# A change to a kernel

A Trainium2 kernel in raw Bass for eight cores. Each change is traced through the code before it is run; then its result is given, and at the end why.

## The inputs

From the reference program:

~~~python
D_MODEL = 1024
BATCH = 2
SEQ = 8192
DEPTH = 1
GRID_W = 64
CTX_LEN = 256
HEAD_DIM = 64
N_Q_HEADS = 8
N_KV_HEADS = 2
GQA_GROUP = N_Q_HEADS // N_KV_HEADS
WINDOW = 128
BLOCK = 128
ROPE_BASE = 10000.0
ROPE_PAIRS = HEAD_DIM // 4
N_GMLP_GROUPS = 8
GMLP_GROUP_DIM = 64
GMLP_WIDTH = N_GMLP_GROUPS * GMLP_GROUP_DIM
CHUNK = 128
FFN_HIDDEN = ((8 * D_MODEL // 3 + 255) // 256) * 256
Q_W = N_Q_HEADS * HEAD_DIM
KV_W = N_KV_HEADS * HEAD_DIM
IN_SPLITS = (Q_W, Q_W + KV_W, Q_W + 2 * KV_W, Q_W + 2 * KV_W + GMLP_WIDTH,
             Q_W + 2 * KV_W + 2 * GMLP_WIDTH, Q_W + 2 * KV_W + 2 * GMLP_WIDTH + D_MODEL)
IN_W = Q_W + 2 * KV_W + 2 * GMLP_WIDTH + 2 * D_MODEL
LN_EPS = 1e-5
NEG_INF = -1e30
DEEPNORM_ALPHA = (2 * DEPTH) ** 0.25
DEEPNORM_BETA = (8 * DEPTH) ** -0.25
kernel_name = 'hybrid_window_gqa_gmlp_dit_block'
def setup_inputs(seed: int = 0) -> dict:
    key = jax.random.key(seed)
    ks = jax.random.split(key, 21)
    f32 = jnp.float32
    def nrm(k, shape, s):
        return jax.random.normal(k, shape, f32) * s
    return {
        'x': nrm(ks[0], (BATCH, SEQ, D_MODEL), 1.0),
        'c': nrm(ks[1], (BATCH, D_MODEL), 1.0),
        'ctx': nrm(ks[2], (BATCH, CTX_LEN, D_MODEL), 1.0),
        'c_ctx': nrm(ks[3], (D_MODEL,), 1.0),
        'w_ada': nrm(ks[4], (DEPTH, D_MODEL, 6 * D_MODEL), 0.5 * D_MODEL ** -0.5),
        'b_ada': nrm(ks[5], (DEPTH, 6 * D_MODEL), 0.02),
        'w_in': nrm(ks[6], (DEPTH, D_MODEL, IN_W), D_MODEL ** -0.5),
        'attn_sink': nrm(ks[7], (DEPTH, N_Q_HEADS), 0.5),
        'gmlp_ln_g': 1.0 + nrm(ks[8], (DEPTH, GMLP_WIDTH), 0.02),
        'gmlp_ln_b': nrm(ks[9], (DEPTH, GMLP_WIDTH), 0.02),
        'w_spatial': nrm(ks[10], (DEPTH, N_GMLP_GROUPS, CHUNK, CHUNK), CHUNK ** -0.5),
        'b_spatial': 1.0 + nrm(ks[11], (DEPTH, N_GMLP_GROUPS, CHUNK), 0.02),
        'w_branch_a': nrm(ks[12], (DEPTH, Q_W, D_MODEL), Q_W ** -0.5),
        'w_branch_b': nrm(ks[13], (DEPTH, GMLP_WIDTH, D_MODEL), GMLP_WIDTH ** -0.5),
        'w_out': nrm(ks[14], (DEPTH, D_MODEL, D_MODEL), DEEPNORM_BETA * D_MODEL ** -0.5),
        'ln1_g': 1.0 + nrm(ks[15], (DEPTH, D_MODEL), 0.02),
        'ln1_b': nrm(ks[16], (DEPTH, D_MODEL), 0.02),
        'w_ffn_in': nrm(ks[17], (DEPTH, D_MODEL, 2 * FFN_HIDDEN), D_MODEL ** -0.5),
        'w_ffn_out': nrm(ks[18], (DEPTH, FFN_HIDDEN, D_MODEL), DEEPNORM_BETA * FFN_HIDDEN ** -0.5),
        'ln2_g': 1.0 + nrm(ks[19], (DEPTH, D_MODEL), 0.02),
        'ln2_b': nrm(ks[20], (DEPTH, D_MODEL), 0.02),
    }
~~~

## The kernel

This version passes the check below. Parts that the changes do not touch are left out, as marked.

~~~python
import numpy as np
from contextlib import ExitStack
import concourse.bass as bass
import concourse.mybir as mybir
from concourse.bass_utils import run_bass_kernel_spmd
F32 = mybir.dt.float32
BF16 = mybir.dt.bfloat16
AF = mybir.ActivationFunctionType
ALU = mybir.AluOpType
NCORES = 8
D = 1024
T = 2048
NT = 16
TH = 2304
NTH = 18
CTX = 256
FFH = 2816
NF = 22
FG = 2
NR = NF // FG
ALPHA = 2.0 ** 0.25
EPS = 1e-5
SEQ = 8192
KB = 1024
ARENA_BYTES = 207 * KB
CELL = 32
BANK = 2048
# ... lines 28 to 31 left out
    def __init__(self):
        self.calls = []
    def __getattr__(self, name):
        def f(*a, **kw):
            self.calls.append((name, a, kw))
            return self
        return f
class Graph:
    ENG = ('pe', 'act', 'dve', 'pool', 'sp')
    ENGINES = 16.0
    MARGIN = 2.0
    PEMARGIN = 0.2
    XMARGIN = 0.15
    def __init__(self):
        self.ops = []
        self.cells = {}
    @staticmethod
    def is_ap(x):
        return hasattr(x, 'ap') and hasattr(x, 'offset') and hasattr(x, 'tensor')
# ... lines 51 to 76 left out
    def free(ap):
        n = 1
        for s, k in list(ap.ap)[1:]:
            n *= int(k)
        return n
# ... lines 82 to 156 left out
        def dep(i, hard):
            if i is not None and i != o.id:
                deps[i] = deps.get(i, False) or hard
# ... lines 160 to 218 left out
        def nxt(e):
            t = free[e]
            while pend[e] and pend[e][0][0] <= t:
                r, p, i = heapq.heappop(pend[e])
                heapq.heappush(avail[e], (p, i))
            if avail[e]:
                return t
            if pend[e]:
                return pend[e][0][0]
            return None
        queues = {'sp': [], 'pool': []}
        now = [0.0]
        def release(i, t_dma):
            for s in ops[i].succ:
                q = ops[s]
                if q.deps[i] and t_dma is not None:
                    q.ready = max(q.ready, t_dma + (self.MARGIN if q.eng != 'sp' else 0.0))
                elif not q.deps[i] and t_dma is None:
                    q.ready = max(q.ready, free[ops[i].eng])
                else:
                    continue
                q.npred -= 1
                if q.npred == 0:
                    heapq.heappush(pend[q.eng], (q.ready, q.prio, q.id))
        def dma_next():
            heads = [q[0] for q in queues.values() if q]
            act = [h for h in heads if h[0] <= now[0] + 1e-9]
            ev = [h[0] for h in heads if h[0] > now[0] + 1e-9]
            if act:
                ev.append(now[0] + min(h[1] for h in act) * sum(h[3] for h in act) / self.ENGINES)
            return min(ev) if ev else None
# ... lines 250 to 302 left out
    def emit(self, nc, es):
# ... lines 304 to 323 left out
        for o in seq:
            e = o.eng
            w = []
            for d in sorted(o.deps, key=lambda d: -ops[d].pos):
                p = ops[d]
                if p.dma:
                    if not o.deps[d] or kdma[e] >> bits[p.id] & 1:
                        continue
                else:
                    if not o.deps[d] or know[e][p.eng] >= p.pos:
                        continue
                w.append(p)
                p.need = True
                for x in self.ENG:
                    know[e][x] = max(know[e][x], p.vc[x])
                kdma[e] |= p.vdma
            waits[o.id] = w
            o.vc = dict(know[e])
            o.vdma = kdma[e]
            if o.dma:
                bits[o.id] = ndma
                for k, last in enumerate(sem_last):
                    if last.eng == e and kdma[e] >> bits[last.id] & 1:
                        o.sem = k
                        o.semval = last.semval + 16
                        sem_last[k] = o
                        break
                else:
                    o.sem = len(sem_last)
                    o.semval = 16
                    sem_last.append(o)
                o.vdma |= 1 << ndma
                ndma += 1
            else:
                o.vc[e] = max(o.vc[e], o.pos)
        for e in self.ENG:
            n = 0
            for o in order[e]:
                if not o.dma and o.need:
                    n += 1
                    o.tick = n
        sems = {e: es.enter_context(nc.semaphore("s_" + e)) for e in self.ENG}
        dsems = [es.enter_context(nc.semaphore("d_%d" % k)) for k in range(len(sem_last))]
        block = es.enter_context(nc.Block())
        reg = {'pe': block.tensor, 'act': block.scalar, 'dve': block.vector, 'pool': block.gpsimd, 'sp': block.sync}
        last = {e: None for e in self.ENG}
        for e in self.ENG:
            def body(engine, items=order[e], e=e):
                for o in items:
                    for p in waits[o.id]:
                        if p.dma:
                            engine.wait_ge(dsems[p.sem], p.semval)
                        else:
                            engine.wait_ge(sems[p.eng], p.tick)
                    ins = o.fn(engine)
                    o.last = ins.ins.name
                    if o.dma:
                        ins.then_inc(dsems[o.sem], 16)
                    elif o.need:
                        ins.then_inc(sems[e], 1)
                if e == 'sp':
                    for o in self.finals:
                        engine.wait_ge(dsems[o.sem], o.semval)
            reg[e](body)
def build_nc(debug_stop=None):
    nc = bass.Bass("TRN2", target_bir_lowering=False)
    es = ExitStack()
    G = Graph()
    def din(name, shape):
        return nc.dram_tensor(name, list(shape), F32, kind="ExternalInput").ap()
    xh = din("xh", [TH, D])
    ctxb = din("ctxb", [CTX, D])
    cvec_d = din("cvec", [128, 16])
    wada_d = din("wada", [24, 128, 8 * 256])
    badac_d = din("badac", [128, 128])
    badag_d = din("badag", [128, 16])
    wqk_d = din("wqk", [5, 128, 8 * 128])
    wu_d = din("wu", [4, 128, 8 * 128])
    wv_d = din("wv", [128, 8 * 128])
    wvb_d = din("wvb", [128, 8 * 512])
    wc1_d = din("wc1", [8, 128, 24 * 128])
    wout_d = din("wout", [128, 8 * 1024])
    wst_d = din("wst", [128, 8 * 128])
    bsbc_d = din("bsbc", [128, 512])
    wff1_d = din("wff1", [NR, 128, FG, 8 * 256])
    wff2_d = din("wff2", [NR, 128, FG * 1024])
    ropec_d = din("ropec", [128, TH])
    ropes_d = din("ropes", [128, TH])
    masks_d = din("masks", [128, 4 * 128])
    ident_d = din("ident", [128, 128])
    perm_d = din("perm", [128, 128])
    esink_d = din("esink", [128, 8])
    glgc_d = din("glgc", [128, 8])
    ln1g_d = din("ln1g", [128, D])
    ln1b_d = din("ln1b", [128, D])
    ln2g_d = din("ln2g", [128, D])
    ln2b_d = din("ln2b", [128, D])
    out_d = nc.dram_tensor("out", [T, D], F32, kind="ExternalOutput").ap()
    gate_d = [nc.dram_tensor("gate%d" % i, [1, D], F32, kind="Internal").ap() for i in range(2)]
    arena = es.enter_context(nc.sbuf_tensor("arena", [128, ARENA_BYTES // 2], BF16))
    psum = es.enter_context(nc.psum_tensor("psum", [128, 4096], F32))
    def at(kib, dtype, *shape):
        off = int(kib * KB)
        esz = 4 if dtype == F32 else 2
        n = int(np.prod(shape))
        assert off % 32 == 0 and off + n * esz <= ARENA_BYTES, (off, n * esz)
        a = arena[:, off // 2: off // 2 + n * esz // 2]
        if dtype == F32:
            a = a.bitcast(F32)
        if len(shape) == 2:
            a = a.rearrange('p (a b) -> p a b', a=shape[0])
        elif len(shape) == 3:
            a = a.rearrange('p (a b c) -> p a b c', a=shape[0], b=shape[1])
        elif len(shape) == 4:
            a = a.rearrange('p (a b c d) -> p a b c d', a=shape[0], b=shape[1], c=shape[2])
        return a
    def bk(i, n=1):
        return psum[:, i * 512:(i + n) * 512]
    def bkb(i):
        return psum[:, i * 512:(i + 1) * 512].bitcast(BF16)
    def flat(a):
        return a.rearrange('p a b -> p (a b)') if len(a.shape) == 3 else a
    cst = [0]
    def const(dtype, *shape):
        esz = 4 if dtype == F32 else 2
        off = cst[0]
        cst[0] += (int(np.prod(shape)) * esz + 31) // 32 * 32
        return at(off / KB, dtype, *shape)
    ident = const(BF16, 128)
    perm = const(BF16, 128)
    masks = const(BF16, 4, 128)
    esink = const(F32, 8)
    esk = const(F32, 8)
    modc = const(F32, 4, 4, 8)
    badac = const(F32, 4, 4, 8)
    cvec = const(F32, 16)
    sc = const(BF16, 16)
    glgc = const(F32, 8)
    badag = at(206, F32, 2, 8)
    gcol = at(206.0625, F32, 2, 8)
    bias2 = const(F32, 4, 128)
    g2bc = const(F32, 1024)
    neghalf = const(F32, 8)
    NST = 12
    stt = const(F32, NST, 16)
    mvr = const(F32, NST, 8)
    dens = const(F32, 2, 2, 8)
    assert cst[0] <= 10 * KB, cst[0]
    hT = at(10, BF16, 8, TH)
    h2T = hT[:, :, 0:T]
    qT = yaT = at(46, BF16, 4, 4, 512)
    guT = ybT = at(62, BF16, 4, 4, 512)
    xmid = [at(78 + 4 * t, F32, D) for t in range(NT)]
    merged = [at(94, BF16, 8, 8, 128), at(126, BF16, 8, 8, 128)]
    kT = at(120, BF16, TH)
    kcT = at(124.5, BF16, CTX)
    vaug = at(125, BF16, NTH, 2, 66)
    vcaug = at(129.75, BF16, 2, 2, 66)
    vnp = [at(102, BF16, 8, 512), at(131, BF16, 8, 512)]
    wst = at(139, BF16, 8, 128)
    ones = at(141, BF16, 64)
    wada0 = [at(46 + 4 * i, BF16, 8, 256) for i in range(8)]
    xr = [at(x, F32, D) for x in (78, 82, 86, 90, 102, 106, 131, 135)]
    def xslot(n):
        return xr[n if n < 8 else n % 4]
    wada1 = [at(98, BF16, 8, 256), at(88, BF16, 8, 256)]
    xnb = [at(x, BF16, D) for x in (110, 112, 94, 96)]
    gvb = [at(114 + 2 * i, F32, 512) for i in range(3)]
    wqk = at(142, BF16, 5, 8, 128)
    wv = at(152, BF16, 8, 128)
    wu = at(154, BF16, 4, 8, 128)
    wvb = at(162, BF16, 8, 512)
    hcT = at(170, BF16, 8, CTX)
    ropec = at(174, F32, TH)
    ropes = at(183, F32, TH)
    qraw = [at(192 + i, BF16, 512) for i in range(2)]
    rt = [at(194 + 4 * i, F32, 2, 512) for i in range(2)]
    g1bc = at(202, F32, 1024)
    wada1b = [at(194, BF16, 8, 256), at(88, BF16, 8, 256)]
    PT = [at(78, BF16, 5, 8, 128), at(110, BF16, 5, 8, 128)]
    sbt = [at(166, F32, 512), at(172, F32, 512)]
    yatm = [at(168 + i, BF16, 512) for i in range(3)]
    wc1 = [at(x, BF16, 24, 128) for x in (154, 160, 142, 182, 188)]
    th = [at(150, F32, 2, 512), at(174, F32, 2, 512), at(178, F32, 2, 512)]
    woutb = at(182, BF16, 8, 1024)
    wstage = at(198, F32, 1024)
    xr2 = [at(46, F32, D), at(62, F32, D)]
    ln1g = at(50, F32, D)
    ln1b = at(66, F32, D)
    xnb2 = [at(166 + 2 * i, BF16, D) for i in range(2)]
    w1 = [at(x, BF16, FG, 8, 256) for x in (198, 142, 158)]
    w2 = [at(x, BF16, FG, 1024) for x in (54, 58, 70, 74, 46)]
    w2st = [at(170, F32, 512), at(180, F32, 512)]
    sgb = [at(172 + 2 * i, F32, 512) for i in range(2)]
    actb = [at(x, BF16, FG, 1024) for x in (176, 150, 154, 50, 62, 66)]
    y0 = [at(182 + 4 * i, F32, D) for i in range(2)]
    junk = at(190, F32, D)
    ln2b = at(166, F32, D)
    ln2g = at(194, F32, D)
    spq = []
    def load(dst, src, queued=False, **kw):
        if queued and spq:
            kw['order'] = spq[-1:]
        o = G.op('sp', lambda e: e.dma_start(out=dst, in_=src), **kw)
        if queued:
            spq.append(o)
        return o
    fifo = []
    def cast_load(dst, src, queued=False, **kw):
        if queued and fifo:
            kw['order'] = list(kw.get('order', ())) + fifo[-1:]
        o = G.op('pool', lambda e: e.dma_start(out=dst, in_=src, max_dma_last_dim=4096), **kw)
        if queued:
            fifo.append(o)
        return o
    def turn_dma(dst, src):
        return G.op('sp', lambda e: e.dma_start_transpose(out=dst, in_=src))
    def mm(out, pairs, part=4):
        n = len(pairs)
        for i0 in range(0, n, part):
            def f(e, i0=i0):
                for i in range(i0, min(i0 + part, n)):
                    r = e.matmul(out, lhsT=pairs[i][0], rhs=pairs[i][1], start=(i == 0), stop=(i == n - 1))
                return r
            o = G.op('pe', f)
        return o
    st_i = [0]
    def stats(src, n, both=False):
        s = st_i[0] % NST
        st_i[0] += 1
        st, mv = stt[:, s], mvr[:, s]
        for i in range(n // 512):
            G.op('dve', lambda e, i=i: e.bn_stats(out=st[:, 6 * i:6 * i + 6], in_=src[:, 512 * i:512 * i + 512]))
        G.op('dve', lambda e: e.bn_aggr(out=mv[:, 0:2], in_=st[:, 0:6 * (n // 512)]))
        G.op('dve', lambda e: e.tensor_scalar(out=mv[:, 2:3], in0=mv[:, 1:2], scalar1=EPS, scalar2=None, op0=ALU.add))
        G.op('dve', lambda e: e.tensor_scalar(out=mv[:, 5:6], in0=mv[:, 0:1], scalar1=-1.0, scalar2=None, op0=ALU.mult))
        G.op('pool', lambda e: e.tensor_tensor(out=mv[:, 3:4], in0=mv[:, 2:3], in1=neghalf[:, 0:1], op=ALU.pow))
        if both:
            G.op('pool', lambda e: e.tensor_scalar(out=mv[:, 4:5], in0=mv[:, 5:6], scalar1=mv[:, 3:4], scalar2=1.0,
                                                   op0=ALU.mult, op1=ALU.mult))
            return mv[:, 3:4], mv[:, 4:5]
        return mv[:, 3:4], mv[:, 5:6]
    class Banks:
        def __init__(self, *b):
            self.b, self.i = b, 0
        def __call__(self):
            self.i += 1
            return self.b[(self.i - 1) % len(self.b)]
    def col_block(h, w, bank):
        kind, q = {0: 0, 1: 1, 3: 2, 4: 3}[h // 4], h % 4
        pm = bk(bank)[:, 0:4]
        def f(e):
            for s in range(2):
                for k in range(8):
                    r = e.matmul(pm[:, 2 * s:2 * s + 2], lhsT=w[:, k, s * 128:(s + 1) * 128], rhs=sc[:, k:16:8],
                                 start=(k == 0), stop=(k == 7))
            return r
        G.op('pe', f, dur=16 * 0.055)
        dst, ba = modc[:, kind, q, 0:4], badac[:, kind, q, 0:4]
        if kind in (1, 3):
            G.op('dve', lambda e: e.scalar_tensor_tensor(out=dst, in0=pm, scalar=1.0, in1=ba, op0=ALU.add, op1=ALU.add))
        else:
            G.op('dve', lambda e: e.tensor_tensor(out=dst, in0=pm, in1=ba, op=ALU.add))
    def gate_block(h, w, bank):
        which, q = (0, h - 8) if h < 12 else (1, h - 20)
        pm = bk(bank)[:, 0:4]
        def f(e):
            for s in range(2):
                for k in range(8):
                    r = e.matmul(pm[:, 2 * s:2 * s + 2], lhsT=w[:, k, s * 128:(s + 1) * 128], rhs=sc[:, k:16:8],
                                 start=(k == 0), stop=(k == 7))
            return r
        G.op('pe', f, dur=16 * 0.055)
        col = gcol[:, which]
        G.op('dve', lambda e: e.tensor_tensor(out=col[:, 2 * q:2 * q + 2], in0=pm[:, 0:4:2],
                                              in1=badag[:, which, 2 * q:2 * q + 2], op=ALU.add))
        if q < 3:
            return
        if which == 0:
            G.op('dve', lambda e: e.tensor_scalar(out=col, in0=col, scalar1=0.5, scalar2=None, op0=ALU.mult))
        row = gate_d[which]
        load(row.rearrange('a (p c) -> (a p) c', c=8), col)
        load((g2bc if which else g1bc), row.to_broadcast([128, D]))
    def mcol(kind, chunk, which):
        i = (chunk % 2) * 2 + which
        return modc[:, kind, chunk // 2, i:i + 1]
    tiles = [('x', i) for i in range(NTH)] + [('c', i) for i in range(2)]
    def x_load(n, **kw):
        kind, ti = tiles[n]
        src = (ctxb if kind == 'c' else xh)[ti * 128:(ti + 1) * 128, :]
        if 4 <= n < 8:
            return cast_load(xslot(n), src, queued=True, **kw)
        return load(xslot(n), src, queued=True, **kw)
    nx = [0]
    def a1_norm(first, n):
        xs = []
        for i in range(n):
            src, dst = xslot(first + i), xnb[nx[0] % 4]
            nx[0] += 1
            rstd, mu = stats(src, 1024)
            G.op('pool', lambda e, src=src, dst=dst, rstd=rstd, mu=mu: e.tensor_scalar(
                out=dst, in0=src, scalar1=mu, scalar2=rstd, op0=ALU.add, op1=ALU.mult))
            xs.append(dst)
        return xs
    def a1_turn(xs, c, bank):
        n = len(xs)
        pt = bk(bank)[:, 0:128 * n]
        def f(e):
            for i in range(n):
                r = e.matmul(pt[:, i * 128:(i + 1) * 128], lhsT=xs[i][:, c * 128:(c + 1) * 128], rhs=ident,
                             start=True, stop=True)
            return r
        G.op('pe', f, dur=n * 0.058)
        return pt
    def a1_mod(first, n, c, pt, dve):
        kind, ti = tiles[first]
        which = 0 if kind == 'x' else 1
        dst = (hcT if which else hT)[:, c, ti * 128:ti * 128 + 128 * n]
        sc_, sh_ = mcol(1, c, which), mcol(0, c, which)
        if not dve:
            G.op('act', lambda e: e.activation(out=dst, in_=pt, func=AF.Identity, scale=sc_, bias=sh_))
        else:
            G.op('dve', lambda e: e.tensor_scalar(out=dst, in0=pt, scalar1=sc_, scalar2=sh_, op0=ALU.mult, op1=ALU.add))
    def a1(first, n, banks, split=False):
        xs = a1_norm(first, n)
        for c in range(8):
            a1_mod(first, n, c, a1_turn(xs, c, banks()), split and c % 2 == 1)
    qk_i = [0]
    def qk_unit(m, hcol, n, dst, banks, pbanks):
        pq = bk(banks())[:, 0:n]
        mm(pq, [(wqk[:, m, k, :], hT[:, k, hcol:hcol + n]) for k in range(8)])
        qk_turn(pq, hcol, n, dst, pbanks)
    def qk_turn(pq, hcol, n, dst, pbanks):
        ps = bk(pbanks())[:, 0:n]
        r = qk_i[0] % 2
        qk_i[0] += 1
        qr = qraw[r][:, 0:n]
        a, b_ = rt[r][:, 0, 0:n], rt[r][:, 1, 0:n]
        G.op('act', lambda e: e.activation(out=qr, in_=pq, func=AF.Copy))
        G.op('pe', lambda e: e.matmul(ps, lhsT=perm, rhs=qr, start=True, stop=True))
        G.op('dve', lambda e: e.tensor_tensor(out=a, in0=pq, in1=ropec[:, hcol:hcol + n], op=ALU.mult))
        G.op('dve', lambda e: e.tensor_tensor(out=b_, in0=ps, in1=ropes[:, hcol:hcol + n], op=ALU.mult))
        G.op('pool', lambda e: e.tensor_tensor(out=dst, in0=a, in1=b_, op=ALU.add))
    def k_unit(g, banks, pbanks=None):
        n = 512 if g < 4 else 256
        qk_unit(4, g * 512, n, kT[:, g * 512:g * 512 + n], banks, pbanks or banks)
    def q_unit(m, g, banks, pbanks=None):
        qk_unit(m, g * 512, 512, qT[:, g, m, :], banks, pbanks or banks)
    def v_unit(n, banks):
        kind, ti = tiles[n]
        src = hT if kind == 'x' else hcT
        dst = (vaug if kind == 'x' else vcaug)[:, ti, :, 0:64]
        pv = bk(banks())[:, 0:128]
        mm(pv, [(src[:, k, ti * 128:(ti + 1) * 128], wv[:, k, :]) for k in range(8)], 8)
        G.op('act', lambda e: e.activation(out=dst, in_=pv.rearrange('p (a b) -> p a b', a=2), func=AF.Copy))
    def kc_unit(banks):
        pq = bk(banks())[:, 0:CTX]
        mm(pq, [(wqk[:, 4, k, :], hcT[:, k, :]) for k in range(8)])
        G.op('act', lambda e: e.activation(out=kcT, in_=pq, func=AF.Copy))
    gelus = []
    def u_unit(m, g, banks):
        pq = bk(banks())
        mm(pq, [(wu[:, m, k, :], hT[:, k, g * 512:(g + 1) * 512]) for k in range(8)])
        u_gelu(pq, m, g)
    def u_gelu(pq, m, g):
        gelus.append(G.op('act', lambda e: e.activation(out=guT[:, g, m, :], in_=pq, func=AF.Gelu_apprx_tanh)))
    def vn(t):
        return vnp[t // 8][:, t % 8]
    def vb_unit(t, banks):
        pq = bk(banks())
        mm(pq, [(hT[:, k, t * 128:(t + 1) * 128], wvb[:, k, :]) for k in range(8)])
        gv = gvb[t % 3]
        gelus.append(G.op('act', lambda e: e.activation(out=gv, in_=pq, func=AF.Gelu_apprx_tanh)))
        rstd, mu = stats(gv, 512)
        G.op('pool', lambda e: e.tensor_scalar(out=vn(t), in0=gv, scalar1=mu, scalar2=rstd, op0=ALU.add, op1=ALU.mult))
    att_i = [0]
    bk_qk = Banks(0, 2)
    bk_misc = Banks(5)
    def att(j):
        g, tt = j // 4, slice((j % 4) * 128, (j % 4 + 1) * 128)
        P = PT[j % 2]
# ... lines 705 to 707 left out
        for s in (0, 2, 1, 3, 4):
            b0 = bk_qk()
            ks = srcs[s][0]
            def f(e, b0=b0, ks=ks):
                for kv in range(2):
                    i = e.matmul(bk(b0 + kv), lhsT=ks[kv * 64:(kv + 1) * 64, :], rhs=qT[kv * 64:(kv + 1) * 64, g, :, tt],
                                 start=True, stop=True)
                return i
# ... lines 716 to 718 left out
            if s in (0, 2):
                mi = (0 if j == 0 else 1) if s == 0 else (3 if j == NT - 1 else 2)
                G.op('dve', lambda e, s=s, mi=mi: e.tensor_tensor(
                    out=P[:, s], in0=P[:, s], in1=masks[:, mi:mi + 1, :].to_broadcast([128, 8, 128]), op=ALU.mult))
        pf = bk(bk_misc())
        def f(e):
            for c in range(4):
                for gi in range(2):
                    i = e.matmul(pf[gi * 64:(gi + 1) * 64, c * 128:(c + 1) * 128],
                                 lhsT=vn(j)[:, (2 * c + gi) * 64:(2 * c + gi + 1) * 64], rhs=wst[:, 2 * c + gi, :],
                                 start=True, stop=True)
            return i
# ... lines 731 to 741 left out
            def f(e, kv=kv):
                for h in range(4):
                    for s in range(5):
                        i = e.matmul(ob[:, h, 0:65], lhsT=P[:, s, kv * 4 + h, :], rhs=srcs[s][1][:, kv, 0:65],
                                     start=(s == 0), stop=(s == 4))
                return i
# ... lines 748 to 755 left out
        if j in (3,):
            pt = bkb(bk_misc())
            def f(e):
                for c in range(4):
                    i = e.transpose(pt[:, c * 128:(c + 1) * 128], ya[:, c * 128:(c + 1) * 128], ident)
                return i
# ... lines 762 to 767 left out
    def c1_slot(i):
        return wc1[i if i < 5 else (i - 5) % 3]
    def c1_load(i):
        cast_load(flat(c1_slot(i)), wc1_d[i % 8])
    def c1_unit(i, g, banks):
        w = c1_slot(i)
        m = i % 8
        t2 = th[c1_i[0] % 3]
        c1_i[0] += 1
        ht = slice(g * 512, (g + 1) * 512)
        for x in range(2):
            pg = bk(banks())
            mm(pg, [(w[:, 8 + 8 * x + k, :], hT[:, k, ht]) for k in range(8)])
            G.op('act', lambda e, x=x, pg=pg: e.activation(out=t2[:, x], in_=pg, func=AF.Tanh, scale=0.5))
        for x, y in enumerate((yaT, ybT)):
            pa = bk(banks())
            mm(pa, [(w[:, 4 * x + k, :], y[:, g, k, :]) for k in range(4)])
            G.op('dve', lambda e, x=x, pa=pa: e.scalar_tensor_tensor(out=t2[:, x], in0=t2[:, x], scalar=1.0, in1=pa,
                                                                     op0=ALU.add, op1=ALU.mult))
        dst = merged[g // 2][:, 4 * (g % 2):4 * (g % 2) + 4, m, :]
        G.op('pool', lambda e: e.tensor_tensor(
            out=dst, in0=t2[:, 0].rearrange('p (a b) -> p a b', a=4),
            in1=t2[:, 1].rearrange('p (a b) -> p a b', a=4), op=ALU.add))
    def wout_step(k):
        load(wstage, wout_d[:, k * 1024:(k + 1) * 1024])
        G.op('pool', lambda e: e.tensor_tensor(out=woutb[:, k, :], in0=wstage, in1=g1bc, op=ALU.mult))
# ... lines 794 to 816 left out
                                                               bias=mcol(2, c, 0)))
    def load_w1(i):
        for fi in range(FG):
            cast_load(flat(w1[i % 3][:, fi]), wff1_d[i % NR][:, fi])
    w2st_i = [0]
    def load_w2(i):
        for q in range(2 * FG):
            stg = w2st[w2st_i[0] % 2]
            w2st_i[0] += 1
            fi, hs = q // 2, slice((q % 2) * 512, (q % 2 + 1) * 512)
            load(stg, wff2_d[i % NR][:, q * 512:(q + 1) * 512])
            G.op('pool', lambda e, fi=fi, hs=hs, stg=stg: e.tensor_tensor(
                out=w2[i % 5][:, fi, hs], in0=stg, in1=g2bc[:, hs], op=ALU.mult))
    def ab(i):
        return actb[i % 3] if i < 6 else actb[i % 6]
    gu_i = [0]
    def gu(i, tg, fi, banks):
        sg = sgb[gu_i[0] % 2]
        gu_i[0] += 1
        w = w1[i % 3]
        tok = slice((tg % 2) * 512, (tg % 2 + 1) * 512)
        ps = []
        for x in range(2):
            ps.append(bk(banks()))
            mm(ps[x], [(w[:, fi, k, x * 128:(x + 1) * 128], h2T[:, k, tg * 512:(tg + 1) * 512])
                       for k in range(8)])
        G.op('act', lambda e: e.activation(out=sg, in_=ps[0], func=AF.Silu))
        G.op('dve', lambda e: e.tensor_tensor(out=ab(i)[:, fi, tok], in0=ps[1], in1=sg, op=ALU.mult))
    def dn(rounds, t, b0, last):
        tk = slice((t % 8) * 128, (t % 8 + 1) * 128)
        for half in range(2):
            mm(bk(b0 + half), [(ab(i)[:, fi, tk], w2[i % 5][:, fi, half * 512:(half + 1) * 512])
                               for i in rounds for fi in range(FG)])
        acc = xmid[t]
        if last:
            tail(t, b0)
        elif rounds[0] % NR == 0:
            G.op('dve', lambda e: e.scalar_tensor_tensor(out=acc, in0=acc, scalar=ALPHA, in1=bk(b0, 2), op0=ALU.mult,
                                                         op1=ALU.add))
        else:
            G.op('dve', lambda e: e.tensor_tensor(out=acc, in0=bk(b0, 2), in1=acc, op=ALU.add))
    G.finals = []
    held = []
    def tail(t, b0):
        acc = xmid[t]
        y = y0[t % 2]
        s = st_i[0] % NST
        st_i[0] += 1
        st, mv = stt[:, s], mvr[:, s]
        def half(h):
            return slice(h * 512, (h + 1) * 512)
        rs = dens[:, t % 2, 0, 0:1]
        if t == NT - 1:
            for h in range(2):
                G.op('dve', lambda e, h=h: e.tensor_tensor(out=bk(b0 + h), in0=bk(b0 + h), in1=acc[:, half(h)], op=ALU.add))
                G.op('dve', lambda e, h=h: e.bn_stats(out=st[:, 6 * h:6 * h + 6], in_=bk(b0 + h)))
            G.op('dve', lambda e: e.bn_aggr(out=mv[:, 0:2], in_=st[:, 0:12]))
            G.op('dve', lambda e: e.tensor_scalar(out=rs, in0=mv[:, 1:2], scalar1=EPS, scalar2=None, op0=ALU.add))
            G.op('pool', lambda e: e.tensor_tensor(out=rs, in0=rs, in1=neghalf[:, 0:1], op=ALU.pow))
            for h in range(2):
                G.op('dve', lambda e, h=h: e.scalar_tensor_tensor(
                    out=bk(b0 + h), in0=bk(b0 + h), scalar=mv[:, 0:1], in1=ln2g[:, half(h)], op0=ALU.subtract,
                    op1=ALU.mult))
            held[0]()
            for h in range(2):
                G.op('dve', lambda e, h=h: e.scalar_tensor_tensor(
                    out=acc[:, half(h)], in0=bk(b0 + h), scalar=rs, in1=ln2b[:, half(h)], op0=ALU.mult,
                    op1=ALU.add))
                G.finals.append(load(out_d[t * 128:(t + 1) * 128, half(h)], acc[:, half(h)]))
            return
        for h in range(2):
            G.op('dve', lambda e, h=h: e.scalar_tensor_tensor(
                out=bk(b0 + h), in0=bk(b0 + h), scalar=1.0, in1=acc[:, half(h)], op0=ALU.mult, op1=ALU.add,
                accum_out=st[:, h:h + 1]))
        G.op('dve', lambda e: e.tensor_scalar(out=mv[:, 0:1], in0=st[:, 0:1], scalar1=st[:, 1:2], scalar2=-1.0 / D,
                                              op0=ALU.add, op1=ALU.mult))
        G.op('act', lambda e: e.activation(out=junk, in_=bk(b0, 2), func=AF.Square, bias=mv[:, 0:1], scale=1.0,
                                           accum_out=st[:, 8:9]))
        yy = bk(b0, 2) if t == NT - 2 else y
        G.op('dve', lambda e: e.scalar_tensor_tensor(out=yy, in0=bk(b0, 2), scalar=mv[:, 0:1], in1=ln2g, op0=ALU.add,
                                                     op1=ALU.mult))
        G.op('dve', lambda e: e.tensor_scalar(out=rs, in0=st[:, 8:9], scalar1=1.0 / D, scalar2=EPS, op0=ALU.mult,
                                              op1=ALU.add))
        G.op('pool', lambda e: e.tensor_tensor(out=rs, in0=rs, in1=neghalf[:, 0:1], op=ALU.pow))
        def close():
            if t == NT - 2:
                G.op('dve', lambda e: e.scalar_tensor_tensor(out=acc, in0=yy, scalar=rs, in1=ln2b, op0=ALU.mult,
                                                             op1=ALU.add))
            else:
                G.op('act', lambda e: e.activation(out=acc, in_=y, func=AF.Copy, scale=rs))
                G.op('pool', lambda e: e.tensor_tensor(out=acc, in0=acc, in1=ln2b, op=ALU.add))
            G.finals.append(load(out_d[t * 128:(t + 1) * 128, :], acc))
        if t == NT - 2:
            held.append(close)
        else:
            close()
    load(cvec, cvec_d)
    load(flat(badac.rearrange('p a b c -> p a (b c)')), badac_d)
    for n in range(4):
        x_load(n)
    G.op('pool', lambda e: e.memset(neghalf, -0.5))
    G.op('act', lambda e: e.activation(out=sc, in_=cvec, func=AF.Silu))
    first = (0, 4, 1, 5, 2, 6, 3, 7)
    def first_load(i):
        return cast_load(flat(wada0[i]), wada_d[first[i]], queued=True)
    first_load(0)
    cast_load(ident, ident_d, queued=True)
    first_load(1)
    for q in range(4):
        if q:
            first_load(2 * q)
            l0 = first_load(2 * q + 1)
        if q < 2:
            for m in (2 * q, 2 * q + 1):
                cast_load(flat(wu[:, m]), wu_d[m], queued=True)
        elif q == 2:
            cast_load(flat(wqk[:, 4]), wqk_d[4], queued=True)
            cast_load(perm, perm_d, queued=True)
    def rope_load(a, b, after):
        load(ropec[:, a:b], ropec_d[:, a:b], queued=True, after=after)
        load(ropes[:, a:b], ropes_d[:, a:b], queued=True, after=after)
    def keep_warm(w, bank):
        po = bk(bank)
        def f(e):
            for i in range(4):
                r = e.matmul(po, lhsT=w[:, i, 0:128], rhs=flat(w)[:, 0:512], start=True, stop=True)
            return r
        G.op('pe', f, dur=4 * 0.216)
    xs = a1_norm(0, 4)
    for q in range(4):
        pts = [a1_turn(xs, c, 6 + c % 2) for c in (2 * q, 2 * q + 1)]
        for i in (2 * q, 2 * q + 1):
            col_block(first[i], wada0[i], 5)
            if 2 <= i <= 6:
                for _ in range(2):
                    keep_warm(wada0[i], 5)
        for c in (2 * q, 2 * q + 1):
            a1_mod(0, 4, c, pts[c % 2], c % 2 == 1)
        for m in range(5):
            def f(e, m=m, q=q):
                for k in (2 * q, 2 * q + 1):
                    w = wu[:, m, k, :] if m < 4 else wqk[:, 4, k, :]
                    r = e.matmul(bk(m), lhsT=w, rhs=hT[:, k, 0:512], start=(k == 0), stop=(k == 7))
                return r
            G.op('pe', f)
    rope_load(0, 512, [l0])
    x_load(4)
    x_load(5)
    x_load(6)
    x_load(7)
    lq = lx = cast_load(flat(wqk[:, 0]), wqk_d[0], queued=True)
    lq = lx = cast_load(flat(wqk[:, 1]), wqk_d[1], queued=True)
    lq = lx = cast_load(flat(wqk[:, 2]), wqk_d[2], queued=True)
    lq = lx = cast_load(flat(wqk[:, 3]), wqk_d[3], queued=True)
    lw = cast_load(flat(wv), wv_d, queued=True)
    lv = cast_load(flat(wvb), wvb_d, queued=True)
    rope_load(512, 1024, [lq])
    for n in range(8, 12):
        x_load(n, after=[lx])
    G.op('pool', lambda e: e.memset(vaug[:, :, :, 64:66], 1.0))
    G.op('pool', lambda e: e.memset(vcaug[:, :, :, 64:66], 1.0))
    G.op('pool', lambda e: e.memset(ones, 1.0))
    ada = [12, 13, 14, 15, 16, 17, 18, 19, 8, 9, 10, 11, 20, 21, 22, 23]
    ada_i, ada_n = [0], [0]
    def ada_slot(i):
        return (wada1 if i < 8 else wada1b)[i % 2]
    def ada_load():
        i = ada_n[0]
        ada_n[0] += 1
        if i < 16:
            cast_load(flat(ada_slot(i)), wada_d[ada[i]], order=[lw])
    def ada_step(bank):
        i = ada_i[0]
        ada_i[0] += 1
        if i < 16:
            (gate_block if ada[i] // 4 in (2, 5) else col_block)(ada[i], ada_slot(i), bank)
            ada_load()
    A2B = Banks(0, 1, 2, 3, 4)
    B67 = Banks(5, 6, 7)
    def qk(g):
        k_unit(g, A2B)
        for m in range(4):
            q_unit(m, g, A2B)
    for m in range(4):
        u_gelu(bk(m), m, 0)
    qk_turn(bk(4), 0, 512, kT[:, 0:512], Banks(5))
    for m in range(2):
        q_unit(m, 0, A2B)
    a1(4, 4, B67)
    for m in range(2, 4):
        q_unit(m, 0, A2B)
    for m in range(4):
        u_unit(m, 1, A2B)
    qk(1)
    cast_load(flat(wst), wst_d, queued=True)
    lw = cast_load(flat(masks), masks_d, queued=True)
    rope_load(1024, TH, [lw])
    load(esink, esink_d, after=[lw])
    load(glgc, glgc_d, after=[lw])
    load(flat(badag), badag_d, after=[lw])
    load(flat(bias2), bsbc_d, after=[lw])
    for t in range(8):
        vb_unit(t, A2B)
        v_unit(t, A2B)
        if t == 3:
            a1(8, 4, B67)
            for n in range(12, 16):
                x_load(n)
    for m in range(4):
        u_unit(m, 2, A2B)
    for t in range(8, 12):
        vb_unit(t, A2B)
    a1(12, 4, B67)
    for n in range(16, 20):
        x_load(n)
    ada_load()
    for m in range(4):
        u_unit(m, 3, A2B)
        if m == 0:
            a1(16, 2, B67)
        if m == 2:
            a1(18, 2, B67)
            ada_load()
        if m == 3:
            ada_step(A2B())
    for t in range(12, 16):
        vb_unit(t, A2B)
        if t - 12 < 3:
            q_unit(t - 12, 2, A2B)
        if t % 2:
            ada_step(A2B())
    kc_unit(A2B)
    v_unit(18, A2B)
    v_unit(19, A2B)
    k_unit(4, A2B)
    v_unit(16, A2B)
    pr = bk(A2B())
    def f(e):
        for g in range(8):
            i = e.matmul(pr[(g % 2) * 64:(g % 2 + 1) * 64, (g // 2) * 128:(g // 2 + 1) * 128], lhsT=ones, rhs=wst[:, g, :],
                         start=True, stop=True)
        return i
    G.op('pe', f)
    for c in range(4):
        G.op('dve', lambda e, c=c: e.scalar_tensor_tensor(
            out=bias2[:, c, :], in0=pr[:, c * 128:(c + 1) * 128], scalar=glgc[:, 4 + c:5 + c], in1=bias2[:, c, :],
            op0=ALU.mult, op1=ALU.add))
    G.op('act', lambda e: e.activation(out=esk, in_=esink, func=AF.Exp), after=gelus[-1:])
    B67 = Banks(6, 7)
    k_unit(2, B67, bk_misc)
    v_unit(8, B67)
    v_unit(9, B67)
    fill = [lambda m=m: q_unit(m, 2, B67, bk_misc) for m in range(3, 4)]
    fill += [lambda: k_unit(3, B67, bk_misc)]
    fill += [lambda m=m: q_unit(m, 3, B67, bk_misc) for m in range(4)]
    vs = [10, 11, 12, 13, 14, 15, 17]
    for j in range(4):
        att(j)
        ada_step(bk_misc())
        for q in range(2):
            if fill:
                fill.pop(0)()
            if vs:
                v_unit(vs.pop(0), B67)
    c1_load(0)
    c1_load(1)
    for f in fill:
        f()
    for i in range(2, 5):
        c1_load(i)
    c1 = [(m, 0) for m in range(4)]
    for m in range(8):
        c1 += [(m, 1)] + ([(m + 4, 0)] if m < 4 else [])
    wo = 0
    att(4)
    ada_step(bk_misc())
    att(5)
    ada_step(bk_misc())
    nj = 6
    for n, (m, g) in enumerate(c1):
        c1_unit(m, g, B67)
        if g == 1 and m < 3:
            c1_load(m + 5)
        if g == 1 and m >= 5:
            c1_load(m + 3)
        if g == 1 and m == 4:
            for k in range(8):
                wout_step(k)
        if nj < NT:
            att(nj)
            nj += 1
        if n % 2 == 0 or n == len(c1) - 1:
            ada_step(bk_misc())
    load(ln1g, ln1g_d)
    load(ln1b, ln1b_d)
    B34 = Banks(3, 4)
    B0126 = Banks(0, 1, 2, 6)
    for m in range(8):
        c2(m, B34)
        for g in range(2, 4):
            c1_unit(8 + m, g, B0126)
        if m + 3 < 8:
            c1_load(8 + m + 3)
        if m == 5:
            load_w1(0)
    B4 = Banks(4, 5)
    load_w1(1)
    load_w2(0)
    load_w1(2)
    load_w2(1)
    seq = []
    for half in range(2):
        base = half * NR
        sets = [(0, 1), (2, 3), (4, 5), (6, 7), (8, 9, 10)] if half == 0 else [(0, 1), (2, 3), (4, 5), (6, 7, 8, 9, 10)]
        seq.append((half, [tuple(base + r for r in s) for s in sets]))
    GUB = Banks(0, 1, 6)
    w1_next, w2_next = [3], [2]
    def gu_round(i):
        half = i // NR
        r = [lambda tg=tg, fi=fi: gu(i, tg, fi, GUB) for tg in (2 * half, 2 * half + 1) for fi in range(FG)]
        def last(f=r[-1]):
            f()
            if w1_next[0] < 2 * NR:
                load_w1(w1_next[0])
                w1_next[0] += 1
        r[-1] = last
        return r
    allsets = seq[0][1] + seq[1][1]
    todo = []
    for s in allsets:
        todo.append([u for i in s for u in gu_round(i)])
    todo[0] = [todo[0][k] for k in (0, 1, 4, 5, 2, 3, 6, 7)]
    late = [lambda t=t: c2(t, B4) for t in range(8, NT)]
    nu = [0]
    def tick():
        nu[0] += 1
        if nu[0] % 4 == 1 and late:
            late.pop(0)()
    for u in todo[0]:
        tick()
        u()
    dn_i = [0]
    last_dn = None
    for n, s in enumerate(allsets):
        half = s[0] // NR
        fill = list(todo[n + 1]) if n + 1 < len(todo) else []
        per = -(-len(fill) // 8)
        lastset = s[-1] % NR == NR - 1
        while w2_next[0] <= s[-1]:
            load_w2(w2_next[0])
            w2_next[0] += 1
        for q in range(8):
            t = 8 * half + q
            tick()
            if n == len(allsets) - 1:
                b0 = (2, 4, 0, 6)[q % 4]
            else:
                b0 = 2 if n < 2 or dn_i[0] % 2 == 0 else 4
            dn(s, t, b0, lastset)
            dn_i[0] += 1
            lo, hi = q * per, (q + 1) * per
            if n == len(allsets) - 2:
                lo, hi = q * 3 // 2, (q + 1) * 3 // 2 if q < 7 else len(fill)
            if n < 3 and q == 6:
                hi = lo
            elif n < 3 and q == 7:
                lo -= per
            for u in fill[lo:hi]:
                tick()
                u()
        nxt = allsets[n + 1] if n + 1 < len(allsets) else ()
        for i in nxt:
            if w2_next[0] <= i:
                load_w2(w2_next[0])
                w2_next[0] += 1
        if n == 1:
            load(ln2g, ln2g_d)
            load(ln2b, ln2b_d)
    G.emit(nc, es)
    es.close()
    nc._graph = G
    return nc
def _rope_tables(start):
    pos = np.concatenate([np.arange(start, start + T), np.arange(start - 128, start), np.arange(start + T, start + T + 128)])
    rows = (pos // 64).astype(np.float64)
    cols = (pos % 64).astype(np.float64)
    inv = 10000.0 ** (-np.arange(16, dtype=np.float64) / 16)
    C = np.zeros((64, TH), np.float64)
    Sg = np.zeros((64, TH), np.float64)
    for d in range(64):
        p_ = rows if d < 32 else cols
        dd = d % 32
        i = dd % 16
        ang = p_ * inv[i]
        C[d] = np.cos(ang)
        Sg[d] = -np.sin(ang) if dd < 16 else np.sin(ang)
    C = C.astype(np.float32)
    Sg = Sg.astype(np.float32)
    return np.concatenate([C, C], 0), np.concatenate([Sg, Sg], 0)
def _perm_matrix():
    P = np.zeros((128, 128), np.float32)
    for m in range(128):
        d = m % 64
        dd = d % 32
        partner = d + 16 if dd < 16 else d - 16
        P[(m // 64) * 64 + partner, m] = 1.0
    return P
def prep_inputs(inp):
    f = lambda a: np.ascontiguousarray(np.asarray(a, dtype=np.float32))
    x = f(inp['x']); c = f(inp['c']); ctx = f(inp['ctx']); c_ctx = f(inp['c_ctx'])
    w_ada = f(inp['w_ada'])[0]; b_ada = f(inp['b_ada'])[0]; w_in = f(inp['w_in'])[0]
    sink = f(inp['attn_sink'])[0]
    glg = f(inp['gmlp_ln_g'])[0]; glb = f(inp['gmlp_ln_b'])[0]
    w_s = f(inp['w_spatial'])[0]; b_s = f(inp['b_spatial'])[0]
    w_a = f(inp['w_branch_a'])[0]; w_b = f(inp['w_branch_b'])[0]; w_out = f(inp['w_out'])[0]
    ln1g = f(inp['ln1_g'])[0]; ln1b = f(inp['ln1_b'])[0]; ln2g = f(inp['ln2_g'])[0]; ln2b = f(inp['ln2_b'])[0]
    w_ffn_in = f(inp['w_ffn_in'])[0]; w_ffn_out = f(inp['w_ffn_out'])[0]
    def ktile(w):
        n = w.shape[1]
        return np.ascontiguousarray(w.reshape(8, 128, n).transpose(1, 0, 2)).reshape(128, 8 * n)
    cols = np.arange(6 * D)
    for off in (2 * D, 5 * D):
        cols[off:off + D] = off + np.arange(D).reshape(128, 8).T.reshape(-1)
    wada_t = np.ascontiguousarray(w_ada[:, cols].reshape(8, 128, 24, 256).transpose(2, 1, 0, 3)).reshape(24, 128, 2048)
    qcols = []
    for cc in range(4):
        qcols += list(range(cc * 64, cc * 64 + 64)) + list(range((4 + cc) * 64, (4 + cc) * 64 + 64))
    qkcols = qcols + list(range(512, 640))
    pieces = lambda w: np.ascontiguousarray(w.reshape(8, 128, -1, 128).transpose(2, 1, 0, 3)).reshape(-1, 128, 1024)
    wqk = pieces(w_in[:, qkcols])
    wu = pieces(w_in[:, 768:1280])
    wv = ktile(w_in[:, 640:768])
    wvb = ktile(w_in[:, 1280:1792])
    wga = w_in[:, 1792:2816]
    wgb = w_in[:, 2816:3840]
    wc1 = np.zeros((8, 128, 24, 128), np.float32)
    for m in range(8):
        cs = slice(m * 128, (m + 1) * 128)
        wc1[m, :, 0:4] = w_a[:, cs].reshape(4, 128, 128).transpose(1, 0, 2)
        wc1[m, :, 4:8] = w_b[:, cs].reshape(4, 128, 128).transpose(1, 0, 2)
        wc1[m, :, 8:16] = wga[:, cs].reshape(8, 128, 128).transpose(1, 0, 2)
        wc1[m, :, 16:24] = wgb[:, cs].reshape(8, 128, 128).transpose(1, 0, 2)
    wc1 = wc1.reshape(8, 128, 24 * 128)
# ... lines 1260 to 1316 left out
_NC_CACHE = {}
def kernel(**inputs):
    in_maps = prep_inputs(inputs)
    if 'nc' not in _NC_CACHE:
        _NC_CACHE['nc'] = build_nc(None)
    nc = _NC_CACHE['nc']
    res = run_bass_kernel_spmd(nc, in_maps, core_ids=list(range(NCORES)))
    out = np.zeros((2, SEQ, D), np.float32)
    for core in range(NCORES):
        b = core // 4
        seg = core % 4
        out[b, seg * T:(seg + 1) * T] = res.results[core]["out"]
    return out
~~~

## The check

Each version is built for the chip and then run in the instruction-level simulator with its race detector on. The run must end, and the outputs must be finite and agree with the reference within bounds. A version can fail by a data race, a semaphore race, a deadlock, NaN or inf, wrong values, a read of memory that it has not written, or a refusal by the build. The simulator fills memory that was never written with NaN and refuses most reads of bytes that still belong to an earlier tile. The race detector takes semaphore waits and drains, with what follows from them, as order. Queue order serves between TensorE's matmuls and transposes, except in the row-tile case below; on another engine it does not order a compute instruction's write after an earlier compute instruction's read, whatever the distance. It also counts as data races, when nothing orders them, two engines on one PSUM bank and 32-partition quadrant, reads included; two matmuls from different row tiles of one tiling mode into one bank and quadrant; and two Pool instructions in which different Q7 cores both read or both write the same 16 partitions, the cores being counted from each operand's start partition. A wait on an engine's compute instruction covers its earlier compute instructions. Most reads of SBUF or PSUM bytes last written under another tensor's name are refused, padding included.

## Change 1, to the kernel above

~~~diff
--- before.py
+++ after.py
@@ -486,7 +486,7 @@
     xr = [at(x, F32, D) for x in (78, 82, 86, 90, 102, 106, 131, 135)]
     def xslot(n):
         return xr[n if n < 8 else n % 4]
-    wada1 = [at(98, BF16, 8, 256), at(88, BF16, 8, 256)]
+    wada1 = [at(98, BF16, 8, 256), at(202, BF16, 8, 256), at(88, BF16, 8, 256), at(194, BF16, 8, 256)]
     xnb = [at(x, BF16, D) for x in (110, 112, 94, 96)]
     gvb = [at(114 + 2 * i, F32, 512) for i in range(3)]
     wqk = at(142, BF16, 5, 8, 128)
@@ -499,7 +499,6 @@
     qraw = [at(192 + i, BF16, 512) for i in range(2)]
     rt = [at(194 + 4 * i, F32, 2, 512) for i in range(2)]
     g1bc = at(202, F32, 1024)
-    wada1b = [at(194, BF16, 8, 256), at(88, BF16, 8, 256)]
     PT = [at(78, BF16, 5, 8, 128), at(110, BF16, 5, 8, 128)]
     sbt = [at(166, F32, 512), at(172, F32, 512)]
     yatm = [at(168 + i, BF16, 512) for i in range(3)]
@@ -979,7 +978,9 @@
     ada = [12, 13, 14, 15, 16, 17, 18, 19, 8, 9, 10, 11, 20, 21, 22, 23]
     ada_i, ada_n = [0], [0]
     def ada_slot(i):
-        return (wada1 if i < 8 else wada1b)[i % 2]
+        if i % 2:
+            return wada1[1 if i < 8 else 2]
+        return wada1[0 if i < 12 else 3]
     def ada_load():
         i = ada_n[0]
         ada_n[0] += 1
@@ -1022,22 +1023,28 @@
             a1(8, 4, B67)
             for n in range(12, 16):
                 x_load(n)
+            ada_load()
+            ada_load()
+        if t in (5, 7):
+            ada_step(A2B())
     for m in range(4):
         u_unit(m, 2, A2B)
+        if m % 2:
+            ada_step(A2B())
     for t in range(8, 12):
         vb_unit(t, A2B)
+        if t % 2:
+            ada_step(A2B())
     a1(12, 4, B67)
     for n in range(16, 20):
         x_load(n)
-    ada_load()
     for m in range(4):
         u_unit(m, 3, A2B)
         if m == 0:
             a1(16, 2, B67)
         if m == 2:
             a1(18, 2, B67)
-            ada_load()
-        if m == 3:
+        if m % 2:
             ada_step(A2B())
     for t in range(12, 16):
         vb_unit(t, A2B)
@@ -1072,7 +1079,8 @@
     vs = [10, 11, 12, 13, 14, 15, 17]
     for j in range(4):
         att(j)
-        ada_step(bk_misc())
+        if j % 2:
+            ada_step(bk_misc())
         for q in range(2):
             if fill:
                 fill.pop(0)()
@@ -1089,9 +1097,7 @@
         c1 += [(m, 1)] + ([(m + 4, 0)] if m < 4 else [])
     wo = 0
     att(4)
-    ada_step(bk_misc())
     att(5)
-    ada_step(bk_misc())
     nj = 6
     for n, (m, g) in enumerate(c1):
         c1_unit(m, g, B67)
~~~

### Trace

1. The diff, hunk by hunk.
   - `wada1` grows from two buffers to four, at 98, 202, 88 and 194 KiB. Each is 8·256·2 = 4096 bytes.
   - `wada1b` is removed.
   - `ada_slot`: odd i uses 202 for i < 8, else 88. Even i uses 98 for i < 12, else 194.
   - In the t loop over 0..7, two `ada_load()` calls come at t = 3 and an `ada_step(A2B())` at t = 5 and 7.
   - Steps are added at m = 1, 3 of `u_unit(m, 2)` and at t = 9, 11. The two old `ada_load()` calls go. `u_unit(m, 3)` steps at m = 1, 3.
   - In the att loop, steps run only at j = 1, 3.
   - The steps after `att(4)` and `att(5)` are removed.

2. Numbering of steps. The counter `ada_n` is 2 after t = 3, and each `ada_step` number k consumes block k and then loads block k+2. By hand:
   - t = 5 gives step 0 (loads 2); t = 7 gives step 1 (loads 3).
   - `u_unit(1, 2)` gives step 2 (loads 4); `u_unit(3, 2)` gives step 3 (loads 5).
   - t = 9 gives step 4 (loads 6); t = 11 gives step 5 (loads 7).
   - `u_unit(1, 3)` gives step 6 (loads 8); `u_unit(3, 3)` gives step 7 (loads 9).
   - t = 13 gives step 8 (loads 10); t = 15 gives step 9 (loads 11).
   - j = 1 gives step 10 (loads 12); j = 3 gives step 11 (loads 13).
   - The c1 loop has 4 + 8 + 4 = 16 entries. Its n = 0, 2, 4, 6 give steps 12, 13, 14, 15. Later calls meet `if i < 16` and do nothing.
   All sixteen blocks are consumed.

3. Slot 98 (98 to 102 KiB). Neighbours are `xnb` at 94 and 96, ending at 98, and `xr[4]` and `vnp[0]`, starting at 102. `merged[0]` covers 94 to 110, but the first `c1_unit` comes after step 10, the last reader of slot 98. This slot closes.

4. Slot 202 (202 to 206). Does it collide with `g1bc = at(202, F32, 1024)`? The last block there is 7, read at step 7. `g1bc` is loaded by `gate_block` only when q = 3 and which = 0, that is block h = 11, i = 11, step 11. `rt[1]` ends at 202, and `badag` starts at 206. No value is lost.

5. Slot 88 (88 to 92) overlaps `xr[2]` (86 to 90) and `xr[3]` (90 to 94), which hold tiles 18 and 19 after `x_load(18)` and `x_load(19)`. Is block 9 loaded before `a1(18, 2, B67)` reads them? That read is recorded at m = 2 of `u_unit(m, 3)`; block 9 is loaded at m = 3. Step 6 at m = 1 loads block 8 into slot 98, not 88. The order in the code keeps the data. `PT[0]` ends at 88.

6. Slot 194 (194 to 198). It overlaps `rt[0] = at(194, F32, 2, 512)`, also 4096 bytes, exactly the same range. `qk_turn` writes `a` and `b_` into `rt[r]` with `r = qk_i[0] % 2`. The first block there is 12, loaded at step 10, j = 1. Is any `qk_turn` recorded between that load and step 12?

7. The fill list has six entries: `q_unit(3, 2)`, `k_unit(3)`, and `q_unit(m, 3)` for m = 0..3. Each j pops two, after `att(j)` and the step:
   - j = 0: `q_unit(3, 2)` and `k_unit(3)`.
   - j = 1: step 10 issues `cast_load(flat(ada_slot(12)), wada_d[20])` into 194 to 198; then `q_unit(0, 3)` and `q_unit(1, 3)`.
   - j = 2: `q_unit(2, 3)` and `q_unit(3, 3)`.
   - j = 3: fill is empty.
   Four successive `qk_turn` calls alternate r, so two of them use `rt[0]` whatever the parity. Both have n = 512, so each writes all 4096 bytes per partition.

8. In the old version, the first load into 194 was block 8, issued at old step 6, j = 3, when the fill list was already empty. The new pace moves the first such load to j = 1, ahead of four `qk_turn` calls.

9. Does the graph save the data? It can only add waits between accesses in recorded order; the cell code is left out. With the order kept, the sequence is load of block 12, DVE writes of `rt[0]`, then step 12 reading `w` at c1 n = 0. Nothing reloads block 12. Waits make this orderly, so it is no race, but the weights have been replaced.

10. What step 12 reads. `gate_block(20, w, ...)` has which = 1, q = 0. Its `lhsT=w[:, k, s*128:(s+1)*128]` reads fp32 products as BF16 pairs. Each even BF16 element is the low half of an fp32 product `pq * ropec` or `ps * ropes`, whose bits are practically arbitrary. About one in 256 such halves has an all-ones exponent and is a NaN or infinity. An even output column sums 8·128 = 1024 such elements, so it stays free of them with a chance of about (255/256)^1024 ≈ 2 %. Over 128 even columns NaN or inf is practically certain. Arbitrary exponents also give huge finite values.

11. Path to the output. `col[:, 0:2]` takes the sum, goes to `gate_d[1]`, and returns in `g2bc` at step 15. `load_w2` multiplies by `g2bc[:, hs]`, so columns of `w2` become non-finite. `dn` adds them to `xmid[t]` or its PSUM total, and the layernorm in `tail` spreads them over each row.

12. Is it instead a refused read of another tensor's bytes? Both views are slices of the one `arena` tensor, and every byte has been written, so that check has nothing to refuse.

13. Remaining places. Block 14 is loaded into 194 at step 12, after every `qk_turn`, and is read at n = 4. `woutb` (182 to 198) is first written at n = 12, later than step 14. `badag` is loaded before the t loop, earlier than the first gate step at t = 13. The `badac` load is at the start. Added steps use `A2B()` banks with PE writing and DVE reading, legal operands, and PSUM pairs registered through `G.op`; the dependency body itself is left out.

14. Forecast. The one fault found is certain in recorded order: block 12 in slot 194 is overwritten by `rt[0]` before its matmul. Low halves of fp32 read as BF16 make NaN or inf the first visible result, ahead of a comparison of values. A race would need the unseen dependency code to miss an overlap, which no printed line suggests.

Verdict before the run: it produces NaN or inf (chance of passing: 3 in 100).

### Result

The version produced NaN or inf.

~~~text
NonfiniteError: arena has 30 nan elements, 0.18310546875%
~~~

## Trying a fix

Steps 6 to 10 found it. 30 nan elements at 0.18310546875% make a 16384-element read of `arena`, one 128 by 128 `lhsT`; step 10's rate predicts about 32 all-ones exponents. Block 12's load must follow the last `qk_turn`; no printed region is cleanly free instead.

~~~diff
--- before.py
+++ after.py
@@ -1080,6 +1080,4 @@
     for j in range(4):
         att(j)
-        if j % 2:
-            ada_step(bk_misc())
         for q in range(2):
             if fill:
@@ -1087,4 +1085,6 @@
             if vs:
                 v_unit(vs.pop(0), B67)
+        if j > 1:
+            ada_step(bk_misc())
     c1_load(0)
     c1_load(1)
~~~

Six fill entries leave two at a time, so the list is empty after j = 2, and only then does step 10 load block 12 into 194. Step 11 follows at j = 3, and the numbering of the later steps stays. Slot 98 is still read before the first write of `merged[0]`, and `g1bc` is loaded well after block 7's use. No space is added; a fault in left-out scheduling lines is the small remaining risk. Chance of passing: 93 in 100.

The patched version passed the check.

The pass bears out the move of steps 10 and 11 behind the pops; the patched version was not run on a chip. The patch cures the fault and gives up the early step at j = 1. "no printed region is cleanly free" is false: `g2bc = const(F32, 1024)` has 4096 bytes, and in the printed lines nothing writes it before step 15, so by those lines it could hold blocks 12 and 14; that was not run.

## Why change 1 failed

The deciding rule comes from the code: no other write to a buffer's bytes may be recorded between a load and the last read of the loaded values. Semaphores keep the recorded order, so a chip would also multiply by overwritten weights. Before the change, the pace of the steps alone protected slot 194: its first load was recorded after the last `qk_turn`.

The trace in hindsight. The forecast was right, by the right cause. Steps 6 and 7 decided it, and both hold.

Step 9 rested on the left-out dependency code; the NaN report rather than a race report agrees with it. The path to the output in step 11 was not run, since the check stopped at an `arena` operand. The result bears out step 12: no refused read came first. The patched version keeps the other slots, 98, 202 and 88, with their order up to step 9, which supports steps 3 to 5.

To carry over. When a weight load is moved earlier into a buffer that shares bytes with scratch, list every writer of those bytes recorded between the new load and the matmul that reads it, including units popped from a deferred `fill` list. Check too, as step 5 did for slot 88, that the old content of those bytes has its last read recorded before the new load.
